# Per-head RMS sums in the attention phase: squares split into high and low F32R parts and summed by two accumulating matmuls

A Trainium2 kernel in raw Bass, reviewed for correctness before it was run.

## The reference

~~~python
import math
import jax, jax.numpy as jnp
from jax import lax
import numpy as np
D_MODEL = 1024
BATCH = 1
SEQ = 512
DEPTH = 2
N_A = DEPTH // 2
N_B = DEPTH - N_A
N_HEADS = 16
HEAD_DIM = D_MODEL // N_HEADS
D_FF = 4 * D_MODEL
CONV_W = 3
Q_BLOCK = 128
N_MOD = 6
EPS = 1e-6
kernel_name = "yoco_shortconv_fox_adaln_trunk"
def rms_norm(x, g):
    xf = x.astype(jnp.float32)
    y = xf * lax.rsqrt(jnp.mean(xf * xf, axis=-1, keepdims=True) + EPS)
    return y.astype(x.dtype) * g
def modulate(h, shift, scale):
    return h * (1 + scale[:, None, :]) + shift[:, None, :]
def short_conv_mixer(h, w_in, conv_w, w_out):
    d = h.shape[-1]
    u = h @ w_in
    b_g, c_g, xv = jnp.split(u, 3, axis=-1)
    z = c_g * xv
    zc = lax.conv_general_dilated(
        z, conv_w[:, None, :],
        window_strides=(1,), padding=[(CONV_W - 1, 0)],
        dimension_numbers=("NWC", "WIO", "NWC"),
        feature_group_count=d)
    return (b_g * zc) @ w_out
def squared_relu_mlp(h, w1, w2):
    a = jax.nn.relu(h @ w1)
    return (a * a) @ w2
def shared_kv(x, kv_norm_g, w_kv, k_norm_g, w_f, b_f):
    b, s, d = x.shape
    h = rms_norm(x, kv_norm_g)
    k, v = jnp.split(h @ w_kv, 2, axis=-1)
    k = rms_norm(k.reshape(b, s, N_HEADS, HEAD_DIM), k_norm_g)
    v = v.reshape(b, s, N_HEADS, HEAD_DIM)
    log_f = jax.nn.log_sigmoid((h @ w_f + b_f).astype(jnp.float32))
    F = jnp.cumsum(log_f, axis=1)
    return k, v, jnp.transpose(F, (0, 2, 1))
def fox_mixer(h, q_w, q_norm_g, o_w, k, v, F):
    b, s, d = h.shape
    nblk = s // Q_BLOCK
    q = rms_norm((h @ q_w).reshape(b, s, N_HEADS, HEAD_DIM), q_norm_g)
    q_blocks = q.reshape(b, nblk, Q_BLOCK, N_HEADS, HEAD_DIM).transpose(1, 0, 2, 3, 4)
    F_blocks = F.reshape(b, N_HEADS, nblk, Q_BLOCK).transpose(2, 0, 1, 3)
    offsets = jnp.arange(nblk, dtype=jnp.int32) * Q_BLOCK
    key_pos = jnp.arange(s, dtype=jnp.int32)
    scale = 1.0 / math.sqrt(HEAD_DIM)
    def one_block(args):
        qb, Fq, off = args
        logits = jnp.einsum("bqhd,bkhd->bhqk", qb, k).astype(jnp.float32) * scale
        logits = logits + (Fq[..., :, None] - F[..., None, :])
        q_pos = off + jnp.arange(Q_BLOCK, dtype=jnp.int32)
        causal = key_pos[None, :] <= q_pos[:, None]
        logits = jnp.where(causal[None, None], logits, -1e30)
        p = jax.nn.softmax(logits, axis=-1)
        return jnp.einsum("bhqk,bkhd->bqhd", p.astype(v.dtype), v)
    out = lax.map(one_block, (q_blocks, F_blocks, offsets))
    out = out.transpose(1, 0, 2, 3, 4).reshape(b, s, d)
    return out @ o_w
def setup_inputs(seed: int = 0) -> dict:
    key = jax.random.key(seed)
    ks = jax.random.split(key, 24)
    D, H, hd, FF = D_MODEL, N_HEADS, HEAD_DIM, D_FF
    nrm = lambda k, shape, s: jax.random.normal(k, shape, jnp.float32) * s
    gain = lambda k, shape: 1.0 + 0.05 * jax.random.normal(k, shape, jnp.float32)
    return {
        "x": nrm(ks[0], (BATCH, SEQ, D), 1.0),
        "c": nrm(ks[1], (BATCH, D), 1.0),
        "ada_w": nrm(ks[2], (DEPTH, D, N_MOD * D), 0.5 * D ** -0.5),
        "ada_b": nrm(ks[3], (DEPTH, N_MOD * D), 0.1),
        "norm_mix_g": gain(ks[4], (DEPTH, D)),
        "norm_mlp_g": gain(ks[5], (DEPTH, D)),
        "sc_w_in": nrm(ks[6], (N_A, D, 3 * D), D ** -0.5),
        "sc_conv": nrm(ks[7], (N_A, CONV_W, D), CONV_W ** -0.5),
        "sc_w_out": nrm(ks[8], (N_A, D, D), D ** -0.5),
        "kv_norm_g": gain(ks[9], (D,)),
        "w_kv": nrm(ks[10], (D, 2 * D), D ** -0.5),
        "k_norm_g": gain(ks[11], (hd,)),
        "w_f": nrm(ks[12], (D, H), 0.5 * D ** -0.5),
        "b_f": jax.random.uniform(ks[13], (H,), jnp.float32, 1.0, 6.0),
        "q_w": nrm(ks[14], (N_B, D, D), D ** -0.5),
        "q_norm_g": gain(ks[15], (N_B, hd)),
        "o_w": nrm(ks[16], (N_B, D, D), D ** -0.5),
        "mlp_w1": nrm(ks[17], (DEPTH, D, FF), D ** -0.5),
        "mlp_w2": nrm(ks[18], (DEPTH, FF, D), FF ** -0.5),
    }
def reference(x, c, ada_w, ada_b, norm_mix_g, norm_mlp_g, sc_w_in, sc_conv, sc_w_out,
              kv_norm_g, w_kv, k_norm_g, w_f, b_f, q_w, q_norm_g, o_w, mlp_w1, mlp_w2):
    c_act = jax.nn.silu(c)
    k = v = F = None
    for l in range(DEPTH):
        mod = c_act @ ada_w[l] + ada_b[l]
        sh_m, sc_m, g_m, sh_f, sc_f, g_f = jnp.split(mod, N_MOD, axis=-1)
        h = modulate(rms_norm(x, norm_mix_g[l]), sh_m, sc_m)
        if l < N_A:
            y = short_conv_mixer(h, sc_w_in[l], sc_conv[l], sc_w_out[l])
        else:
            i = l - N_A
            y = fox_mixer(h, q_w[i], q_norm_g[i], o_w[i], k, v, F)
        x = x + g_m[:, None, :] * y
        h = modulate(rms_norm(x, norm_mlp_g[l]), sh_f, sc_f)
        x = x + g_f[:, None, :] * squared_relu_mlp(h, mlp_w1[l], mlp_w2[l])
        if l == N_A - 1:
            k, v, F = shared_kv(x, kv_norm_g, w_kv, k_norm_g, w_f, b_f)
    return x
_drawn_inputs = setup_inputs
def setup_inputs(seed=0):
    import zlib
    import numpy as np
    out = dict(_drawn_inputs(seed))
    spreads = {}
    factors = {'kv_norm_g': 8.0, 'k_norm_g': 8.0, 'w_f': 8.0, 'q_norm_g': 8.0}
    for name, (base, spread) in spreads.items():
        noise = np.random.default_rng([zlib.crc32(name.encode()), seed]).standard_normal(out[name].shape)
        drawn = base * np.exp(spread * noise) if base else spread * noise
        out[name] = __import__('jax').numpy.asarray(drawn.astype(out[name].dtype))
    for name, factor in factors.items():
        out[name] = (out[name] * factor).astype(out[name].dtype)
    return out
~~~

## The kernel before

This version passed the check below.

Parts that the change does not touch are left out, as marked.

~~~python
from contextlib import ExitStack
import concourse.bass as bass
from concourse import mybir
F32 = mybir.dt.float32
F32R = mybir.dt.float32r
BF16 = mybir.dt.bfloat16
ALU = mybir.AluOpType
ACT = mybir.ActivationFunctionType
AX_X = mybir.AxisListType.X
P = 128
D = 1024
T = 512
KT = D // P
TT = T // P
FF = 4 * D
CH = FF // D
HEADS = 16
HD = D // HEADS
CONV = 3
NMOD = 6
EPS = 1e-6
MASKED = -1e30
WIN = 0
WOUT = WIN + 3 * KT
MLP0 = WOUT + KT
KVQ = MLP0 + 2 * CH * KT
OUT = KVQ + 3 * KT
MLP1 = OUT + KT
BLOCKS = MLP1 + 2 * CH * KT
GROUP = 4
QUARTERS = 4
X_BANK = [0, 1, 2, 3, 7, 7, 7, 7]
ADA_STEPS = [(0, 1, 2, 3, 4)] + 3 * [tuple(range(KT - 1))]
ADA_DIRECT = [tuple(k for k in range(KT) if k not in steps) for steps in ADA_STEPS]
STEP_NO = {(q, k): n for n, (q, k) in enumerate((q, k) for q in range(QUARTERS) for k in ADA_STEPS[q])}
DIRECT_NO = {(q, k): n for n, (q, k) in enumerate((q, k) for q in range(QUARTERS) for k in ADA_DIRECT[q])}
KVQ_ORDER = [("k", 0), ("v", 0), ("k", 1), ("q", 0), ("q", 1), ("v", 1)]
KVQ_ORDER += [(kind, j) for j in range(2, KT) for kind in "kqv"]
BLOCK_OF = {name: KVQ + n for n, name in enumerate(KVQ_ORDER)}
NORM_ORDER = [(kind, j) for j in range(KT) for kind in "kq"]
NORM_OF = {name: n for n, name in enumerate(NORM_ORDER)}
SQUARE_OF = {name: n for n, name in enumerate(name for name in KVQ_ORDER if name[0] != "v")}
KVQ_BANK = {(kind, j): 1 if kind == "k" else (0, 2)[(kind == "v") ^ j % 2] for kind, j in KVQ_ORDER}
KVQ_BANK["k", 1] = 7
MISC = 3
SUM_BANK = {name: MISC for name in KVQ_ORDER}
SUM_BANK["q", 0] = 5
SUM_BANK.update({("q", j): 7 for j in range(2, KT)})
SQUARE_SLOT = {name: 0 if name == ("q", 0) else 1 for name in KVQ_ORDER}
R_C, R_MIX, R_MLP, R_CONV, R_KV, R_KN, R_QN = 0, 8, 24, 40, 64, 72, 73
ROWS = 74
P_OFF = [P * (qt * (qt + 1) // 2) for qt in range(TT)]
P_COLS = P * TT * (TT + 1) // 2
LOGITS_AT = {0: (4, 0), 1: (4, 2 * P), 2: (5, 0), 3: (6, 0)}
Q_TILES = (3, 2, 1, 0)
PT_AT = {0: 1, 1: 5, 3: 8, 2: 9}
PT_BLOCKS = 11
def yoco_trunk(nc, x_in, c_in, ada_w, ada_b, norm_mix_g, norm_mlp_g, sc_w_in, sc_conv, sc_w_out,
               kv_norm_g, w_kv, k_norm_g, w_f, b_f, q_w, q_norm_g, o_w, mlp_w1, mlp_w2, out):
    top = [-(-nc.sbuf_base // 64) * 64]
    def at(name, shape, dt, offset):
        return nc.alloc_sbuf_tensor_at(name, shape, dt, offset=offset)
    def size(shape, dt):
        n = 2 if dt == BF16 else 4
        for s in shape[1:]:
            n *= s
        return -(-n // 64) * 64
    def new(name, shape, dt):
        offset = top[0]
        top[0] += size(shape, dt)
        return at(name, shape, dt, offset)
    def region(nbytes):
        offset = top[0]
        top[0] += nbytes
        return offset
    def stacked(offset, specs):
        made = []
        for name, shape, dt in specs:
# ... lines 79 to 104 left out
    y_rows, = stacked(region_kv, [("y_rows", [P, KT, TT, P], F32)])
    wf_hi, wf_lo, wf_raw, fg_u, fg_l, fg_f, fg_p = stacked(region_o, [
        ("wf_hi", [P, KT, P], F32R), ("wf_lo", [P, KT, P], F32R), ("wf_raw", [P, KT, HEADS], F32),
        ("fg_u", [HEADS, T], F32), ("fg_l", [HEADS, T], F32),
        ("fg_f", [HEADS, T], F32),
        ("fg_p", [HEADS, T], BF16)])
    f_parts, = stacked(region_o + 2 * size(act3, F32) - size([P, T], F32), [("f_parts", [96, T], F32R)])
    region_w = region(2 * size([P, GROUP, KT, P], F32))
    w_lo, w_hi = stacked(region_w, [("w_lo", [P, GROUP, KT, P], F32R), ("w_hi", [P, GROUP, KT, P], F32R)])
    raw, = stacked(region_w, [("raw", [P, GROUP, KT, P], F32)])
    rms = new("rms", [P, T], F32)
    ssum = new("ssum", [P, T], F32)
    region_qk = region(2 * size([P, 2, T], F32))
    ta, ty = stacked(region_qk, [("ta", [P, 2, T], F32), ("ty", [P, 2, T], F32)])
    qk, = stacked(region_qk, [("qk", [P, 2, 2, T], F32R)])
    early_hi, = stacked(region_qk + size([P, 2, T], F32), [("early_hi", [P, KT, P], F32R)])
    region_tb = region(size([P, 2, T], F32))
    tb, = stacked(region_tb, [("tb", [P, 2, T], F32)])
    early_raw, = stacked(region_tb, [("early_raw", [P, KT, P], F32)])
    tc = new("tc", [P, 2, T], F32)
    tv = new("tv", [P, T], F32)
    ident = new("ident", [P, P], F32)
    ones = new("ones", [P, P], F32)
    ones_head = new("ones_head", [P, P], F32)
    ident_b = new("ident_b", [P, P], BF16)
    mask_b = new("mask_b", [P, P], BF16)
    v_parts = new("v_parts", [P, TT, 4, HD], F32R)
    neg_f = new("neg_f", [96, T], BF16)
    rows_a = new("rows_a", [ROWS, P], F32)
    rows_b = new("rows_b", [2 * NMOD * KT, P], F32)
    cols = new("cols", [P, ROWS], F32)
    ada_bias = new("ada_bias", [P, 2 * NMOD * KT], F32)
    mod = new("mod", [P, 2 * NMOD * KT], F32)
    gains = new("gains", [P, 4, KT], F32)
    c_act = new("c_act", [P, KT], F32)
    c_tmp = new("c_tmp", [P, KT], F32)
    q_gain = new("q_gain", [P, 1], F32)
    k_gain = new("k_gain", [P, 1], F32)
    eps_col = new("eps_col", [P, 1], F32)
    tok = new("tok", [P, 4, TT], F32)
    bf_col = new("bf_col", [HEADS, 1], F32)
    neg_max = new("neg_max", [P, 2 * TT], F32)
# ... lines 147 to 158 left out
    with ExitStack() as ctx:
        bank = [ctx.enter_context(nc.psum_tensor(f"bank{i}", [P, T], F32)) for i in range(8)]
        def sem(name):
            return ctx.enter_context(nc.semaphore(name))
# ... lines 163 to 199 left out
        norm_y = sem("norm_y")
        norm_v = sem("norm_v")
        norm_ok = sem("norm_ok")
        hs_ok = sem("hs_ok")
        hh_ok = sem("hh_ok")
        h_ok = sem("h_ok")
        hi_ok = sem("hi_ok")
        lo_ok = sem("lo_ok")
        pe_done = sem("pe_done")
        bank_free = sem("bank_free")
        conv0 = sem("conv0")
        conv1 = sem("conv1")
        conv2 = sem("conv2")
        pad_ok = sem("pad_ok")
        g_hi_ok = sem("g_hi_ok")
        g_a = sem("g_a")
        g_ok = sem("g_ok")
        hn_sq = sem("hn_sq")
        hn_pe = sem("hn_pe")
        hn_y = sem("hn_y")
        hn_read = sem("hn_read")
        normed = sem("normed")
        v_copied = sem("v_copied")
        k_hi_ok = sem("k_hi_ok")
        k_ok = sem("k_ok")
        v_turned = sem("v_turned")
        v_hi_ok = sem("v_hi_ok")
        v_ok = sem("v_ok")
        wf_hi_ok = sem("wf_hi_ok")
        wf_ok = sem("wf_ok")
        wf_zero = sem("wf_zero")
        fg_pe = sem("fg_pe")
        fg_act = sem("fg_act")
        fg_sum = sem("fg_sum")
        fg_ok = sem("fg_ok")
        pads_ok = sem("pads_ok")
        q_hi_ok = sem("q_hi_ok")
# ... lines 237 to 257 left out
        HALF = [slice(0, T // 2), slice(T // 2, T)]
        ALL = slice(0, T)
        SPLIT = 3
        SQ = [None] + [n * (KT - 1 + SPLIT - 1) for n in range(3)]
        def norm_no(n, half):
            return 2 * n - 1 + half if n else 0
        ADA_ORDER = [0, 2, 1, 3] + list(range(4, 2 * NMOD * KT // 4))
        ADA_GATE, ADA_MLP, ADA_GATE2, ADA_L1, ADA_ALL = 4, 6, 10, 12, 24
        M_MLP0, M_MIX1, M_MLP1 = QUARTERS + 1, QUARTERS + 2, QUARTERS + 3
        C_IDENT, C_EPS, C_ONES, C_IDENT_B, C_MASK, C_HEAD, C_NEG_F = 1, 2, 3, 4, 5, 7, 8
        KEY_MOVES, QUERY_MOVES, PADS = 3, 2, 6
        OWN = [slice(0, HD), slice(HD, P)]
        @block.sync
        def _(sp):
# ... lines 272 to 300 left out
            for half in range(2):
                sp.dma_start(rows_a[R_KN:R_KN + 1, half * HD:(half + 1) * HD],
                             k_norm_g.rearrange("(a n) -> a n", a=1)).then_inc(rows_more, 16)
                sp.dma_start(rows_a[R_QN:R_QN + 1, half * HD:(half + 1) * HD], q_norm_g).then_inc(rows_more, 16)
            sp.dma_start(bf_col[:], b_f.rearrange("(h a) -> h a", a=1)).then_inc(rows_more, 16)
            def ada_pair(s, layer, part, pair):
# ... lines 307 to 350 left out
            def head_keys(j, half):
                own, other, h = OWN[half], OWN[1 - half], 2 * j + half
                sp.wait_ge(k_ok, j + 1)
                if j:
                    sp.wait_ge(s_ok, TT * (h - 1))
                copy(keys[own, :, half, :], qk[own, :, 1, :]).then_inc(keys_in[half], 16)
                copy(keys[other, 0, half, :], qk[own, 0, 1, :]).then_inc(keys_in[half], 16)
                if j == 0:
                    sp.wait_ge(fg_ok, 1)
                    sp.wait_ge(pads_ok, PADS)
                copy(keys[other.start:other.start + 3, 1, half, :], f_parts[h:h + 65:32, :]).then_inc(keys_in[half], 16)
            def head_queries(j, half):
                own, other, h = OWN[half], OWN[1 - half], 2 * j + half
                sp.wait_ge(q_ok, j + 1)
                if j:
                    sp.wait_ge(s_ok, TT * (h - 1))
                copy(queries[own, :, half, :], qk[own, 0:1, 0, :].broadcast_to([HD, 2, T])).then_inc(queries_in[half], 16)
                copy(queries[other, 0, half, :], qk[own, 1, 0, :]).then_inc(queries_in[half], 16)
            def rest_of_pair(j):
                head_keys(j, 1)
# ... lines 371 to 411 left out
        def _(pool):
# ... lines 413 to 416 left out
                pool.wait_ge(pool_step, steps[0])
            counted = {}
            def after(ins, signal):
                counted[signal.name] = counted.get(signal.name, 0) + 1
                ins.then_inc(signal, 1)
                pool.wait_ge(signal, counted[signal.name])
            def diagonal(t):
                link(pool.memset(t[:], 0.0))
                after(pool.affine_select(out=t[:], in_=t[:], compare_op=ALU.not_equal, fill=1.0, base=0,
                                         pattern=[[-1, P]], channel_multiplier=1), consts)
            diagonal(ident)
            after(pool.memset(eps_col[:], EPS), consts)
            after(pool.memset(ones[:], 1.0), consts)
            after(pool.memset(ada_acc[:, 2 * D:], 0.0), acc_zero)
            diagonal(ident_b)
            link(pool.memset(mask_b[:], 0.0))
            after(pool.affine_select(out=mask_b[:], in_=mask_b[:], compare_op=ALU.is_ge, fill=MASKED,
                                     base=0, pattern=[[-1, P]], channel_multiplier=1), consts)
            link(pool.memset(ones_head[:], 0.0))
            for half in range(2):
                own = slice(half * HD, (half + 1) * HD)
                after(pool.memset(ones_head[own, own], 1.0 / HD), consts)
            after(pool.memset(neg_f[:], 0.0), consts)
            for two in range(NMOD // 2):
                pool.wait_ge(ada_turned, 4 * two + 4)
                after(pool.memset(ada_acc[:, two * 2 * D:(two + 1) * 2 * D], 0.0), acc_zero)
            pool.wait_ge(ada_turned, ADA_ALL)
            pool.dma_start(wf_raw[:], w_f.rearrange("(k p) h -> p k h", p=P)).then_inc(wf_loaded, 16)
            after(pool.memset(wf_hi[:].bitcast(F32), 0.0), wf_zero)
            after(pool.memset(wf_lo[:].bitcast(F32), 0.0), wf_zero)
            for half in range(2):
                other, one = OWN[1 - half], OWN[1 - half].start
                after(pool.memset(keys[other, 1, half, :].bitcast(F32), 0.0), pads_ok)
                link(pool.memset(queries[other, 1, half, :].bitcast(F32), 0.0))
                after(pool.memset(queries[one:one + 3, 1, half, :].bitcast(F32), 1.0), pads_ok)
            after(pool.memset(pt_hi[:, 0, :].bitcast(F32), 0.0), pads_ok)
            after(pool.memset(pt_lo[:, 0, :].bitcast(F32), 0.0), pads_ok)
            f = fg_f[:]
            pool.wait_ge(fg_sum, 1)
            link(pool.tensor_copy(neg_f[0:HEADS, :], f))
# ... lines 457 to 462 left out
        def _(pe):
# ... lines 464 to 492 left out
            def norm_sum(n, half):
# ... lines 494 to 498 left out
                pe.wait_ge(sq_half, norm_no(n, half))
                mm(out, ones[:], tb[:, 1 - half, cols], start=False, stop=True).then_inc(norm_pe, 1)
            def last_blocks(b, hi, lo, n, weights=(w_hi, w_lo)):
                blocks = [b - SPLIT + 1 + i for i in range(SPLIT)]
# ... lines 503 to 542 left out
            def ada_turn(first, last):
                for n in range(first, last):
# ... lines 545 to 548 left out
                    t.then_inc(ada_turned, 1)
            pe.wait_ge(consts, C_ONES)
            pe.wait_ge(rows_in, 16 * 3)
            turn(bank[7][:, 0:R_MLP], rows_a[0:R_MLP, :], ident[0:R_MLP, 0:R_MLP]).then_inc(cols_pe, 1)
# ... lines 553 to 597 left out
            Q = [range(2 * q, 2 * q + 2) for q in range(QUARTERS)]
# ... lines 599 to 687 left out
                    pe.wait_ge(bank_free, BLOCKS - KT + j + 1)
                    if j >= 2:
                        pe.wait_ge(y_ok, j - 1)
                    for t in range(TT):
                        v = turn(bank[4 + j % 2][:, t * P:(t + 1) * P], x[:, j, t * P:(t + 1) * P], ident[:])
                    v.then_inc(y_turned, 1)
                return go
            mlp(MLP0, H_MLP0, G_MLP0, 1, False)
            pe.wait_ge(ada_red, ADA_ALL)
            last_blocks(KVQ - 1, g_hi, g_lo, 2)
            EARLY, LATE = range(0, KT // 2), range(KT // 2, KT)
            def kvq(kind, j, tiles, ready=None, cols=ALL):
                b = BLOCK_OF[kind, j]
                hi, lo = (g_hi, g_lo) if kind == "q" else (h_hi, h_lo)
                last = part_of(b, b % GROUP, bank[KVQ_BANK[kind, j]], hi, lo, tiles, ready, cols)
                if tiles[-1] == KT - 1:
                    last.then_inc(pe_done, 1)
            def head_sum(kind, j):
                pe.wait_ge(hn_sq, SQUARE_OF[kind, j] + 1)
                mm(bank[SUM_BANK[kind, j]][:], ones_head[:], tb[:, SQUARE_SLOT[kind, j], :], start=True,
                   stop=True).then_inc(hn_pe, 1)
            def v_turn(j):
                pe.wait_ge(v_copied, j + 1)
                for t in range(TT):
                    v = turn(bank[MISC][:, t * P:(t + 1) * P], tb[:, 0, t * P:(t + 1) * P], ident[:])
                v.then_inc(v_turned, 1)
            def logits(h):
                half = h % 2
                if h:
                    pe.wait_ge(pt_ok, 3 * h)
                for qt in Q_TILES:
                    at_bank, c0 = LOGITS_AT[qt]
                    c0 += qt * P
                    mm(bank[at_bank][:, c0:c0 + P], ident_b[:], mask_b[:], start=(qt > 0), stop=False,
                       skip_group_check=True)
                pe.wait_ge(keys_in[half], 16 * KEY_MOVES * (h // 2 + 1))
                pe.wait_ge(queries_in[half], 16 * QUERY_MOVES * (h // 2 + 1))
                for qt in Q_TILES:
                    n = max((qt + 1) * P, 2 * P)
# ... lines 727 to 730 left out
                    mm(o, queries[:, 1, half, q_cols], keys[:, 1, half, 0:n], start=False, stop=True,
                       skip_group_check=True).then_inc(s_ok, 1)
            def turn_probs(h):
                pe.wait_ge(p_ok, h + 1)
# ... lines 735 to 742 left out
            def output(h):
# ... lines 744 to 749 left out
                def prob_t(t, kt):
                    return (t[:, PT_AT[kt]:PT_AT[kt] + TT - kt, :] if kt < 3
                            else t[:, 0:PT_AT[3] + 1:PT_AT[3], :])
                def add(kt, t, start=False, stop=False):
                    return mm(bank[7][:, min(kt, 2) * P:T], v_parts[:, kt, first:first + 2, :], prob_t(t, kt),
                              start=start, stop=stop, skip_group_check=True)
# ... lines 756 to 760 left out
                last.then_inc(pv_ok, 1)
            pe.wait_ge(consts, C_NEG_F)
            pe.wait_ge(bank_free, KVQ - 3)
            first_blocks(H_KV, [(bank[0], lambda k: wf_hi[:, k, :], lambda k: wf_lo[:, k, :], fg_pe, (wf_ok, 1)),
# ... lines 765 to 772 left out
            kvq("q", 0, EARLY, lambda k: pe.wait_ge(h_ok, H_Q + k + 1))
            pe.wait_ge(hn_read, NORM_OF["k", 0] + 1)
            v_turn(0)
            kvq("q", 0, LATE, lambda k: pe.wait_ge(h_ok, H_Q + k + 1))
# ... lines 777 to 781 left out
            kvq("q", 1, range(5, KT))
            pe.wait_ge(normed, NORM_OF["q", 0] + 1)
            kvq("v", 1, range(0, 3))
            pe.wait_ge(hn_read, NORM_OF["k", 1] + 1)
            head_sum("q", 1)
            kvq("v", 1, range(3, 4))
# ... lines 788 to 796 left out
            logits(1)
            pe.wait_ge(normed, NORM_OF["k", 1] + 1)
            output(0)
            kvq("k", 2, range(5, KT))
# ... lines 801 to 803 left out
            kvq("q", 2, range(2, 5))
            pe.wait_ge(hn_read, NORM_OF["q", 1] + 1)
            head_sum("k", 2)
            kvq("q", 2, range(5, 6))
            for i in range(1, KT - 1):
# ... lines 809 to 811 left out
                kvq("q", nxt, range(6, KT))
                pe.wait_ge(normed, NORM_OF["q", i] + 1)
                kvq("v", nxt, range(0, 3))
                pe.wait_ge(hn_read, NORM_OF["k", nxt] + 1)
                v_turn(i)
                kvq("v", nxt, range(3, 4))
# ... lines 818 to 822 left out
                kvq("v", nxt, range(6, KT))
                pe.wait_ge(normed, NORM_OF["k", nxt] + 1)
                if nxt < KT - 1:
                    kvq("k", nxt + 1, range(0, 3))
                else:
                    project(1, range(0, 2))
                logits(2 * i + 1)
                pe.wait_ge(hn_read, NORM_OF["q", nxt] + 1)
                output(2 * i)
                if nxt < KT - 1:
# ... lines 833 to 873 left out
        def _(act):
# ... lines 875 to 880 left out
            def split(g, jj, beside=0):
                g, jj = g + jj // GROUP, jj % GROUP
                act.wait_ge(raw_in[jj], 16 * g + (16 - 16 * beside))
                go(w_hi[:, jj, :, :], raw[:, jj, :, :], ACT.Copy).then_inc(hi_ok, 1)
            def split_out(s):
                act.wait_ge(out_raw_in[s], 16)
# ... lines 887 to 911 left out
            def half_square(n, half, i, b):
# ... lines 913 to 919 left out
                s = (i + 1 + half) % 2
                go(tb[:, s, HALF[half]], x[:, j, HALF[half]], ACT.Square).then_inc(sq_ok if i < SPLIT - 1 else sq_half, 1)
            def norm_in_halves(n, b, base, shift):
                half_square(n, 0, SPLIT - 1, b)
# ... lines 924 to 946 left out
            for t in range(1, TT):
                token_square(t)
            act.wait_ge(consts, C_EPS)
            act.wait_ge(ms_ok, TT)
            link(go(tok[:, 1, :], tok[:, 0, :], ACT.Ln, bias=eps_col[:], scale=1.0 / D))
            go(tok[:, 1, :], tok[:, 1, :], ACT.Exp, scale=-0.5).then_inc(norm_y, 1)
            act.wait_ge(inv_ok, 1)
            for t in range(2, TT):
                go(x_unit[:, t, :], x_rows[:, t, :], ACT.Copy, scale=tok[:, 3, t:t + 1]).then_inc(unit_rest_ok, 1)
            def first_tile(j):
                act.wait_ge(unit_turned, j + 1)
# ... lines 958 to 962 left out
                act.wait_ge(hs_ok, H_MIX0 + j + 1)
                go(h_hi[:, j, :], hs_slot(j, ALL), ACT.Copy).then_inc(hh_ok, 1)
            def x_tile(j):
                act.wait_ge(x_turned, j + 1)
                go(x[:, j, :], bank[X_BANK[j]][:], ACT.Copy).then_inc(x_ok, 1)
            def split_early():
                act.wait_ge(raw_in[0], 32)
                go(early_hi[:], early_raw[:], ACT.Copy).then_inc(hi_ok, 1)
            split(0, 0)
            for j in range(5):
# ... lines 973 to 990 left out
            def step_cg(g, jj, j):
                act.wait_ge(pe_done, 4 * g + jj + 1)
                go(z[:, bass.ds(j, 1), CONV - 1:] if not isinstance(j, int) else z[:, j:j + 1, CONV - 1:],
                   bank[jj][:].rearrange("p (a t) -> p a t", a=1), ACT.Copy).then_inc(bank_free, 1)
                if j >= 2:
                    split(g, jj + 3)
            def step_xv(g, jj, j):
                split(g, jj + 3)
            def step_bg(g, jj, j):
# ... lines 1000 to 1003 left out
                act.wait_ge(bank_free, 4 * g + jj + 1)
                go(tile3(g_hi, j), tb[:, jj % 2, :], ACT.Copy).then_inc(g_hi_ok, 1)
                split(g, jj + 3)
            groups(WIN // GROUP, 2, step_cg, True)
# ... lines 1008 to 1018 left out
            def into_stream(first, n):
# ... lines 1020 to 1030 left out
                if n == 2:
                    act.wait_ge(wf_loaded, 16)
                    act.wait_ge(wf_zero, 2)
                    go(wf_hi[:, :, 0:HEADS], wf_raw[:], ACT.Copy).then_inc(wf_hi_ok, 1)
            into_stream(WOUT, 1)
            act.wait_ge(mod_ok, M_MLP0)
            norm_in_halves(1, WOUT + KT - 1, H_MLP0, lambda j: mcol(0, 3, j))
            def mlp(first, g_base, final):
# ... lines 1039 to 1055 left out
                def y_tile(j):
                    act.wait_ge(y_turned, j + 1)
                    go(y_rows[:, j, :, :], bank[4 + j % 2][:].rearrange("p (t f) -> p t f", f=P),
                       ACT.Copy).then_inc(y_ok, 1)
                g0 = first // GROUP
                with act.Fori(0, CH - 1) as c:
# ... lines 1062 to 1073 left out
            def forget_gate():
                act.wait_ge(fg_pe, 1)
                go(fg_u[:], bank[0][0:HEADS, :], ACT.Identity, bias=bf_col[:]).then_inc(fg_act, 1)
                link(go(fg_l[:], bank[0][0:HEADS, :], ACT.Abs, bias=bf_col[:]))
                link(go(fg_l[:], fg_l[:], ACT.Exp, scale=-1.0))
                go(fg_l[:], fg_l[:], ACT.Ln, bias=ones[0:HEADS, 0:1]).then_inc(fg_act, 1)
            def after_block(kind, j):
                b = BLOCK_OF[kind, j] + 3
                split(b // GROUP, b % GROUP)
            def head_square(kind, j):
                act.wait_ge(pe_done, BLOCK_OF[kind, j] + 1)
                if (kind, j) == ("q", 0):
                    act.wait_ge(v_turned, 1)
                elif (kind, j) == ("k", 1):
                    act.wait_ge(hn_pe, NORM_OF["k", 0] + 1)
                elif j:
                    act.wait_ge(hn_pe, NORM_OF[kind, j])
                go(tb[:, SQUARE_SLOT[kind, j], :], bank[KVQ_BANK[kind, j]][:], ACT.Square).then_inc(hn_sq, 1)
            def root_of(kind):
                return (tc[:, 0, :], ty[:, 0, :]) if kind == "q" else (tv[:], ty[:, 1, :])
            def head_root(kind, j):
                act.wait_ge(hn_pe, NORM_OF[kind, j] + 1)
                if j:
                    moves, moved = (QUERY_MOVES, queries_in) if kind == "q" else (KEY_MOVES, keys_in)
                    for half in range(2):
                        act.wait_ge(moved[half], 16 * moves * j)
                half_y2, y = root_of(kind)
                link(go(y, bank[SUM_BANK[kind, j]][:], ACT.Ln, bias=eps_col[:]))
                link(go(y, y, ACT.Exp, scale=-0.5))
                go(half_y2, y, ACT.Square, scale=0.5 ** 0.5).then_inc(hn_y, 1)
            def high(kind, j):
                act.wait_ge(normed, NORM_OF[kind, j] + 1)
                n = "qk".index(kind)
                go(qk[:, 0, n, :], ty[:, n, :], ACT.Copy).then_inc(k_hi_ok if n else q_hi_ok, 1)
            def v_copy(j):
                act.wait_ge(pe_done, BLOCK_OF["v", j] + 1)
                if j == 1:
                    act.wait_ge(hn_pe, NORM_OF["q", 0] + 1)
                if j:
                    act.wait_ge(v_turned, j)
                go(tb[:, 0, :], bank[KVQ_BANK["v", j]][:], ACT.Copy).then_inc(v_copied, 1)
            def v_high(j):
                act.wait_ge(v_turned, j + 1)
                if j:
                    act.wait_ge(pv_ok, 2 * j)
                go(v_parts[:, :, 0::3, :], bank[MISC][:].rearrange("p (t a f) -> p t a f", a=2, f=HD),
                   ACT.Copy).then_inc(v_hi_ok, 1)
            def exponentials(h, first=0, last=TT):
                for i, qt in list(enumerate(Q_TILES))[first:last]:
# ... lines 1123 to 1131 left out
            def probs_high(h):
                for i in range(3):
# ... lines 1134 to 1137 left out
                    go(pt_hi[:, first:first + n, :],
                       bank[4 + i][:, 0:n * P].rearrange("p (b c) -> p b c", c=P),
                       ACT.Copy).then_inc(pt_hi_ok, 1)
            def out_high(h):
                own, other = OWN[h % 2], OWN[1 - h % 2]
                act.wait_ge(pv_ok, h + 1)
                if h >= 2:
                    act.wait_ge(o_ok, h - 1)
                go(o_hi[own, h // 2, :], bank[7][own, :], ACT.Copy).then_inc(o_hi_ok, 1)
                go(rms[own, :], bank[7][other, :], ACT.Copy).then_inc(o_rest_ok, 1)
            act.wait_ge(norm_pe, norm_no(2, 1))
            act.wait_ge(mod_ok, M_MIX1)
# ... lines 1150 to 1223 left out
        def _(dve):
# ... lines 1225 to 1230 left out
            def split(g, jj):
                g, jj = g + jj // GROUP, jj % GROUP
                dve.wait_ge(hi_ok, 4 * g + jj + 1)
                tt(w_lo[:, jj, :, :], raw[:, jj, :, :], w_hi[:, jj, :, :], ALU.subtract).then_inc(lo_ok, 1)
            def split_out(s):
                dve.wait_ge(hi_ok, OUT + GROUP + s + 1)
                tt(out_lo[:, s, :, :], out_raw[:, s, :, :], out_hi[:, s, :, :], ALU.subtract).then_inc(lo_ok, 1)
            def groups(first, n, step, written_out=False, j0=0):
                if written_out:
                    for j in range(n * GROUP):
# ... lines 1241 to 1245 left out
            def add_square(m, s):
                dve.wait_ge(sq_ok, m + 1)
                dve.wait_ge(ss_ok, m)
                tt(ssum[:], ssum[:], tb[:, s, :], ALU.add).then_inc(ss_ok, 1)
            def refine_start(dst, y):
                link(stt(out=dst, in0=y, scalar=-0.5, in1=y, op0=ALU.mult, op1=ALU.mult))
# ... lines 1252 to 1428 left out
            def step_xv(g, jj, j):
# ... lines 1430 to 1432 left out
                z_t = z[:, bass.ds(j, 1), CONV - 1:]
                tt(z_t, bank[jj][:].rearrange("p (a t) -> p a t", a=1), z_t, ALU.mult).then_inc(bank_free, 1)
                split(g, jj + 3)
            def step_bg(g, jj, j):
# ... lines 1437 to 1445 left out
                dve.wait_ge(conv2, j + 1)
                tt(tb[:, s, :], bank[jj][:], ta[:, s, :], ALU.mult).then_inc(bank_free, 1)
                ada_step(g, jj, j, 4)
                dve.wait_ge(g_hi_ok, j + 1)
                dve.wait_ge(bank_free, 4 * g + jj + 1)
                tt(tile3(g_lo, j), tb[:, s, :], tile3(g_hi, j), ALU.subtract).then_inc(g_ok, 1)
                split(g, jj + 3)
            groups(WIN // GROUP, 2, step_cg, True)
# ... lines 1454 to 1470 left out
            def into_stream(first, n, layer, part, before_second_group=None):
# ... lines 1472 to 1490 left out
                if n == 2:
                    dve.wait_ge(wf_hi_ok, 1)
                    tt(wf_lo[:, :, 0:HEADS], wf_raw[:], wf_hi[:, :, 0:HEADS], ALU.subtract).then_inc(wf_ok, 1)
            def mlp_gain():
                ada_reduce(ADA_MLP, ADA_GATE2)
# ... lines 1496 to 1499 left out
            def mlp(layer, first, g_base, final):
                def step_up(c, ada):
                    def step(g, jj, j):
                        s = jj % 2
                        dve.wait_ge(bank_free, 4 * g + jj + 1)
                        tt(tb[:, s, :], ta[:, s, :], ta[:, s, :], ALU.mult).then_inc(g_a, 1)
                        dve.wait_ge(g_a, KT * c + j + (g_base - KT + 1))
                        dve.wait_ge(g_hi_ok, KT * c + j + (g_base + 1))
                        tt(tile3(g_lo, j), tb[:, s, :], tile3(g_hi, j), ALU.subtract).then_inc(g_ok, 1)
                        split(g, jj + 3)
                        if ada:
# ... lines 1511 to 1547 left out
            norm_in_halves(2, KVQ - 1, H_KV, 0, 5, lambda j: cols[:, R_KV + j:R_KV + j + 1], None)
            def after_block(kind, j):
                b = BLOCK_OF[kind, j] + 3
                split(b // GROUP, b % GROUP)
            def root_of(kind):
                return (tc[:, 0, :], ty[:, 0, :]) if kind == "q" else (tv[:], ty[:, 1, :])
            def head_norm(kind, j):
                half_y2, y = root_of(kind)
                n = NORM_OF[kind, j]
                dve.wait_ge(hn_y, n + 1)
                if n:
                    dve.wait_ge(normed, n)
                stt(out=ssum[:], in0=bank[SUM_BANK[kind, j]][:], scalar=EPS, in1=half_y2, op0=ALU.add,
                    op1=ALU.mult).then_inc(hn_read, 1)
                dve.wait_ge(hn_read, n + 1)
                link(stt(out=ssum[:], in0=ssum[:], scalar=1.5, in1=y, op0=ALU.subtract, op1=ALU.mult))
                stt(out=y, in0=bank[KVQ_BANK[kind, j]][:], scalar=q_gain[:] if kind == "q" else k_gain[:],
                    in1=ssum[:], op0=ALU.mult, op1=ALU.mult).then_inc(normed, 1)
            def low(kind, j):
                n = "qk".index(kind)
                dve.wait_ge(k_hi_ok if n else q_hi_ok, j + 1)
                tt(qk[:, 1, n, :], ty[:, n, :], qk[:, 0, n, :], ALU.subtract).then_inc(k_ok if n else q_ok, 1)
            def v_low(j):
                dve.wait_ge(v_hi_ok, j + 1)
                tt(v_parts[:, :, 1:3, :], bank[MISC][:].rearrange("p (t a f) -> p t a f", a=2, f=HD),
                   v_parts[:, :, 0::3, :], ALU.subtract).then_inc(v_ok, 1)
            def maxima(h):
                for i, qt in enumerate(Q_TILES):
                    s = TT * (h % 2) + i
                    at_bank, c0 = LOGITS_AT[qt]
                    dve.wait_ge(s_ok, TT * h + (i + 1 if i < 2 else TT))
                    if h >= 2 and i == 0:
                        dve.wait_ge(exp_ok, TT * (h - 1))
                    nc.vector.tensor_reduce(neg_max[:, s:s + 1], bank[at_bank][:, c0:c0 + (qt + 1) * P], AX_X,
                                            ALU.max, negate=True).then_inc(max_ok, 1)
            def normalize(h):
                for first in (0, 2):
# ... lines 1585 to 1593 left out
            def probs_low(h):
                for i in range(3):
                    dve.wait_ge(pt_hi_ok, 3 * h + i + 1)
                    first, n = ((1, 4), (5, 4), (9, 2))[i]
                    tt(pt_lo[:, first:first + n, :],
                       bank[4 + i][:, 0:n * P].rearrange("p (b c) -> p b c", c=P),
                       pt_hi[:, first:first + n, :], ALU.subtract).then_inc(pt_ok, 1)
            def out_low(h):
                own = OWN[h % 2]
                dve.wait_ge(o_hi_ok, h + 1)
                tt(o_lo[own, h // 2, :], bank[7][own, :], o_hi[own, h // 2, :], ALU.subtract).then_inc(o_own_ok, 1)
                dve.wait_ge(o_rest_ok, h + 1)
                dve.wait_ge(o_own_ok, h + 1)
                tt(o_lo[own, h // 2, :], o_lo[own, h // 2, :], rms[own, :], ALU.add).then_inc(o_ok, 1)
            make_h(H_Q, 2, lambda j: mcol(1, 0, j), g_hi, g_lo, 0, KT // 2)
            after_block("k", 0)
            make_h(H_Q, 2, lambda j: mcol(1, 0, j), g_hi, g_lo, KT // 2, KT)
            dve.wait_ge(fg_act, 2)
            link(ts(fg_u[:], fg_u[:], 0.0, None, ALU.min))
            nc.vector.tensor_tensor_scan(fg_f[:], fg_l[:], fg_u[:], 0.0, ALU.add, ALU.subtract).then_inc(fg_sum, 1)
            head_norm("k", 0)
            after_block("v", 0)
            low("k", 0)
            v_low(0)
            head_norm("q", 0)
            low("q", 0)
            after_block("k", 1)
            after_block("q", 0)
            head_norm("k", 1)
            after_block("q", 1)
            maxima(0)
            normalize(0)
            head_norm("q", 1)
            low("k", 1)
            probs_low(0)
            after_block("v", 1)
            low("q", 1)
            maxima(1)
            normalize(1)
            out_low(0)
            probs_low(1)
            after_block("k", 2)
            for i in range(1, KT - 1):
                nxt = i + 1
                maxima(2 * i)
                head_norm("k", nxt)
                normalize(2 * i)
                out_low(2 * i - 1)
                low("k", nxt)
                v_low(i)
                probs_low(2 * i)
                after_block("q", nxt)
                head_norm("q", nxt)
                maxima(2 * i + 1)
                low("q", nxt)
                normalize(2 * i + 1)
                out_low(2 * i)
                probs_low(2 * i + 1)
                after_block("v", nxt)
                if nxt < KT - 1:
                    after_block("k", nxt + 1)
            maxima(HEADS - 2)
            normalize(HEADS - 2)
            split(OUT // GROUP, 3)
            out_low(HEADS - 3)
            v_low(KT - 1)
            probs_low(HEADS - 2)
            split_out(0)
            maxima(HEADS - 1)
            normalize(HEADS - 1)
            out_low(HEADS - 2)
            probs_low(HEADS - 1)
            split_out(1)
            out_low(HEADS - 1)
            dve.wait_ge(normed, 2 * KT)
            dve.wait_ge(v_copied, KT)
# ... lines 1670 to 1674 left out
_INS = ["x", "c", "ada_w", "ada_b", "norm_mix_g", "norm_mlp_g", "sc_w_in", "sc_conv", "sc_w_out",
        "kv_norm_g", "w_kv", "k_norm_g", "w_f", "b_f", "q_w", "q_norm_g", "o_w", "mlp_w1", "mlp_w2"]
def kernel(**inputs):
# ... lines 1678 to 1682 left out
    for name in _INS:
        a = np.ascontiguousarray(inputs[name])
        arrays[f"in_{name}"] = a
        args.append(nc.dram_tensor(f"in_{name}", a.shape, mybir.dt.from_np(a.dtype), kind="ExternalInput").ap())
    out = nc.dram_tensor("out", arrays["in_x"].shape, F32, kind="ExternalOutput").ap()
# ... lines 1688 to 1691 left out
~~~

## The change

The per-head sums of squares of k and q were one plain fp32 matmul against `ones_head`. For all but the first three blocks, ScalarE now also rounds the square into `sq_hi`, and VectorE forms the remainder `sq_lo` in place. TensorE adds both parts with two F32R matmuls in one PSUM group, which should cost less tensor time at almost the same precision. The new tiles reuse the free half of `tc` and the square's own slot in `tb`, and two semaphores, `hn_hi` and `hn_lo`, order the three engines.

~~~diff
--- before.py
+++ after.py
@@ -46,8 +46,10 @@
 SUM_BANK = {name: MISC for name in KVQ_ORDER}
 SUM_BANK["q", 0] = 5
 SUM_BANK.update({("q", j): 7 for j in range(2, KT)})
 SQUARE_SLOT = {name: 0 if name == ("q", 0) else 1 for name in KVQ_ORDER}
+WHOLE_SQUARES = (("k", 0), ("q", 0), ("k", 1))
+PARTS_OF = {name: n for n, name in enumerate(name for name in NORM_ORDER if name not in WHOLE_SQUARES)}
 R_C, R_MIX, R_MLP, R_CONV, R_KV, R_KN, R_QN = 0, 8, 24, 40, 64, 72, 73
 ROWS = 74
 P_OFF = [P * (qt * (qt + 1) // 2) for qt in range(TT)]
 P_COLS = P * TT * (TT + 1) // 2
@@ -119,14 +121,17 @@
     qk, = stacked(region_qk, [("qk", [P, 2, 2, T], F32R)])
     early_hi, = stacked(region_qk + size([P, 2, T], F32), [("early_hi", [P, KT, P], F32R)])
     region_tb = region(size([P, 2, T], F32))
     tb, = stacked(region_tb, [("tb", [P, 2, T], F32)])
+    sq_lo, = stacked(region_tb + size([P, T], F32), [("sq_lo", [P, T], F32R)])
     early_raw, = stacked(region_tb, [("early_raw", [P, KT, P], F32)])
-    tc = new("tc", [P, 2, T], F32)
+    region_tc = region(size([P, 2, T], F32))
+    tc, = stacked(region_tc, [("tc", [P, 2, T], F32)])
+    sq_hi, = stacked(region_tc + size([P, T], F32), [("sq_hi", [P, T], F32R)])
     tv = new("tv", [P, T], F32)
     ident = new("ident", [P, P], F32)
     ones = new("ones", [P, P], F32)
-    ones_head = new("ones_head", [P, P], F32)
+    ones_head = new("ones_head", [P, P], F32R)
     ident_b = new("ident_b", [P, P], BF16)
     mask_b = new("mask_b", [P, P], BF16)
     v_parts = new("v_parts", [P, TT, 4, HD], F32R)
     neg_f = new("neg_f", [96, T], BF16)
@@ -214,8 +219,10 @@
         g_hi_ok = sem("g_hi_ok")
         g_a = sem("g_a")
         g_ok = sem("g_ok")
         hn_sq = sem("hn_sq")
+        hn_hi = sem("hn_hi")
+        hn_lo = sem("hn_lo")
         hn_pe = sem("hn_pe")
         hn_y = sem("hn_y")
         hn_read = sem("hn_read")
         normed = sem("normed")
@@ -431,12 +438,12 @@
             diagonal(ident_b)
             link(pool.memset(mask_b[:], 0.0))
             after(pool.affine_select(out=mask_b[:], in_=mask_b[:], compare_op=ALU.is_ge, fill=MASKED,
                                      base=0, pattern=[[-1, P]], channel_multiplier=1), consts)
-            link(pool.memset(ones_head[:], 0.0))
+            link(pool.memset(ones_head[:].bitcast(F32), 0.0))
             for half in range(2):
                 own = slice(half * HD, (half + 1) * HD)
-                after(pool.memset(ones_head[own, own], 1.0 / HD), consts)
+                after(pool.memset(ones_head[own, own].bitcast(F32), 1.0 / HD), consts)
             after(pool.memset(neg_f[:], 0.0), consts)
             for two in range(NMOD // 2):
                 pool.wait_ge(ada_turned, 4 * two + 4)
                 after(pool.memset(ada_acc[:, two * 2 * D:(two + 1) * 2 * D], 0.0), acc_zero)
@@ -702,11 +709,17 @@
                 last = part_of(b, b % GROUP, bank[KVQ_BANK[kind, j]], hi, lo, tiles, ready, cols)
                 if tiles[-1] == KT - 1:
                     last.then_inc(pe_done, 1)
             def head_sum(kind, j):
-                pe.wait_ge(hn_sq, SQUARE_OF[kind, j] + 1)
-                mm(bank[SUM_BANK[kind, j]][:], ones_head[:], tb[:, SQUARE_SLOT[kind, j], :], start=True,
-                   stop=True).then_inc(hn_pe, 1)
+                out = bank[SUM_BANK[kind, j]][:]
+                if (kind, j) in WHOLE_SQUARES:
+                    pe.wait_ge(hn_sq, SQUARE_OF[kind, j] + 1)
+                    mm(out, ones_head[:].bitcast(F32), tb[:, SQUARE_SLOT[kind, j], :], start=True, stop=True).then_inc(hn_pe, 1)
+                else:
+                    pe.wait_ge(hn_hi, PARTS_OF[kind, j] + 1)
+                    mm(out, ones_head[:], sq_hi[:], start=True, stop=False)
+                    pe.wait_ge(hn_lo, PARTS_OF[kind, j] + 1)
+                    mm(out, ones_head[:], sq_lo[:], start=False, stop=True).then_inc(hn_pe, 1)
             def v_turn(j):
                 pe.wait_ge(v_copied, j + 1)
                 for t in range(TT):
                     v = turn(bank[MISC][:, t * P:(t + 1) * P], tb[:, 0, t * P:(t + 1) * P], ident[:])
@@ -1088,8 +1101,12 @@
                     act.wait_ge(hn_pe, NORM_OF["k", 0] + 1)
                 elif j:
                     act.wait_ge(hn_pe, NORM_OF[kind, j])
                 go(tb[:, SQUARE_SLOT[kind, j], :], bank[KVQ_BANK[kind, j]][:], ACT.Square).then_inc(hn_sq, 1)
+                if (kind, j) not in WHOLE_SQUARES:
+                    act.wait_ge(hn_sq, SQUARE_OF[kind, j] + 1)
+                    act.wait_ge(hn_pe, NORM_OF[kind, j])
+                    go(sq_hi[:], tb[:, SQUARE_SLOT[kind, j], :], ACT.Copy).then_inc(hn_hi, 1)
             def root_of(kind):
                 return (tc[:, 0, :], ty[:, 0, :]) if kind == "q" else (tv[:], ty[:, 1, :])
             def head_root(kind, j):
                 act.wait_ge(hn_pe, NORM_OF[kind, j] + 1)
@@ -1562,8 +1579,11 @@
                 dve.wait_ge(hn_read, n + 1)
                 link(stt(out=ssum[:], in0=ssum[:], scalar=1.5, in1=y, op0=ALU.subtract, op1=ALU.mult))
                 stt(out=y, in0=bank[KVQ_BANK[kind, j]][:], scalar=q_gain[:] if kind == "q" else k_gain[:],
                     in1=ssum[:], op0=ALU.mult, op1=ALU.mult).then_inc(normed, 1)
+            def square_low(kind, j):
+                dve.wait_ge(hn_hi, PARTS_OF[kind, j] + 1)
+                tt(sq_lo[:], tb[:, 1, :], sq_hi[:], ALU.subtract).then_inc(hn_lo, 1)
             def low(kind, j):
                 n = "qk".index(kind)
                 dve.wait_ge(k_hi_ok if n else q_hi_ok, j + 1)
                 tt(qk[:, 1, n, :], ty[:, n, :], qk[:, 0, n, :], ALU.subtract).then_inc(k_ok if n else q_ok, 1)
@@ -1619,8 +1639,9 @@
             low("q", 0)
             after_block("k", 1)
             after_block("q", 0)
             head_norm("k", 1)
+            square_low("q", 1)
             after_block("q", 1)
             maxima(0)
             normalize(0)
             head_norm("q", 1)
@@ -1630,16 +1651,18 @@
             low("q", 1)
             maxima(1)
             normalize(1)
             out_low(0)
+            square_low("k", 2)
             probs_low(1)
             after_block("k", 2)
             for i in range(1, KT - 1):
                 nxt = i + 1
                 maxima(2 * i)
                 head_norm("k", nxt)
                 normalize(2 * i)
                 out_low(2 * i - 1)
+                square_low("q", nxt)
                 low("k", nxt)
                 v_low(i)
                 probs_low(2 * i)
                 after_block("q", nxt)
@@ -1647,8 +1670,10 @@
                 maxima(2 * i + 1)
                 low("q", nxt)
                 normalize(2 * i + 1)
                 out_low(2 * i)
+                if nxt < KT - 1:
+                    square_low("k", nxt + 1)
                 probs_low(2 * i + 1)
                 after_block("v", nxt)
                 if nxt < KT - 1:
                     after_block("k", nxt + 1)
~~~

## The check

The check is the build for the chip, then a run in the instruction-level simulator with its race detector on. The run must end, and the outputs must be finite and agree with the reference within bounds. The ways it can end:

A. it passes
B. a data race: two accesses to the same memory (SBUF, PSUM or DRAM) that nothing orders, a PSUM bank conflict among them
C. a semaphore race: a wait that different increments can meet, or an increment or clear that is not ordered with a wait and can change what the wait sees
D. deadlock or hang: instructions wait on each other for ever, whether the build finds the cycle, the simulator stops, or the run times out
E. NaN or inf turns up in an output or on the way
F. wrong values: finite, but they differ from the reference by more than the check allows
G. a read of memory that was never written or still holds another tile's data, or an access out of bounds
H. the build refuses the kernel: no space, an operand or instruction that the hardware rules do not allow, or a check of the builder such as low-precision accumulation
I. the chip stops the program with an error

## The review, before the run

**Counts.**
- `NORM_ORDER` has 16 names. Removing k0, q0 and k1 leaves 13, numbered q1=0, k2=1, q2=2, k3=3 and so on.
- VectorE calls `square_low` for q1 and k2 before the loop, then q2..q7 (six) and k3..k7 (five) inside it. That is 13, in the same order.
- At i=6 the guard `if nxt < KT - 1` skips the missing k8.
- `hn_hi` rises only on ScalarE and `hn_lo` only on VectorE, so no wait can be met by a different increment.

**`tb[:, 1, :]` / `sq_lo` (same bytes).**
- ScalarE squares, waits on its own `hn_sq`, then copies to `sq_hi` with `hn_hi`.
- VectorE waits `hn_hi` before its in-place subtract, so both the square and ScalarE's read are finished.
- TensorE waits `hn_lo` before reading `sq_lo`.
- The next square waits `hn_pe >= NORM_OF[kind, j]`. That increment sits on the low matmul, so it covers the in-place write and both matmul reads.
- For q1 the wait is `hn_pe >= 3`, after k1's whole-square sum has read the slot.
- `v_copy` and `v_turn` use slot 0.

**`sq_hi` on `tc[:, 1, :]`.**
- The visible attention code uses only `tc[:, 0, :]`, in `root_of`.
- `tc` was a plain `new` tile, so no older overlay was declared on its region.
- If `make_h` used this half, its `h_ok` signals reach TensorE through the q0 block, before `hn_pe` reaches 3.
- Reuse across blocks is closed by the same `hn_pe` chain. After q7, VectorE waits `normed` 16.

**PSUM.** The sum banks are unchanged. `start=True, stop=False` then `start=False, stop=True` run with only a wait between them, so no other group's start intervenes. Per the Trainium skill's "PSUM — Partial Sum Buffer", only the first matmul clears the written bits and the second adds. Readers still wait for `hn_pe`, directly or through `hn_y`.

**Deadlock: the least trusted place.** `head_sum` now waits for VectorE in the middle of its group, so `square_low` must not sit behind work that needs a later TensorE step.
- q1: TensorE already waited `hn_read` 3, which comes from `head_norm("k", 1)`. `square_low` follows directly, and `head_square("q", 1)` was already required.
- q nxt, from q2: the sum overwrites bank 7, which `output(2i-1)` used. So `out_low(2i-1)` already had to read bank 7 first, and `square_low` is the next VectorE operation after it.
- k2 and k nxt+1: `square_low` follows `normalize(2i+1)` and `out_low(2i)`. Their matmuls, `logits(2i+1)` and `output(2i)`, precede the sum on TensorE. `probs_low(2i+1)`, which the next `logits` needs, comes after it.
- A cycle would follow if ScalarE ran `head_root` of that k before `out_high(2i)`. ScalarE's sequence is left out, but VectorE's order argues against this.
- `low("k", nxt)` is now delayed until q nxt's block is done. That block's weights were split one round earlier, so the weight queue should not close a loop.

**Types and build.**
- `ones_head` is F32R and is written through `.bitcast(F32)`, as `wf_hi` and the ones in `queries` already are. Zero and 1/64 are powers-of-two cases that rounding leaves exact.
- The whole-square path bitcasts `ones_head` back, so both operands are F32. The split path has F32R on both sides.
- `region(size(...))` keeps the SBUF layout unchanged.
- Two more semaphores are few against the 256 on the core ("Trainium Architecture — The Big Picture"), of which some are reserved.

**Uninitialised reads.** All of `ones_head` is zeroed before its two blocks are filled, and TensorE waits `C_NEG_F`, which is later. `sq_hi` and `sq_lo` are written in full width.

**Numerics.** The weights are exact and the remainder is kept, so the error is only the rounding of `sq_lo`. Even with gains of 8 on both q and k, this is the split the kernel already relies on for its other F32R matmuls.

Chances: A 86, B 3, C 1, D 5, E 1, F 2, G 0, H 2, I 0.

Forecast: A

## The result

The version passed the check.

## An earlier try

An earlier version of this change deadlocked:

~~~text
DeadlockException: Deadlock detected!
simulate(): machine quiescent with 12 timeline(s) still parked — deadlock:
  core 0 I-11024: parked on SemWait { wait: SyncWait { sync_type: semaphore, id: 96, ant_name: Some("barrier_Pool_Activation_PE_DVE_SP_gather"), wait_mode: sem_ge_imm, wait_value: Some(4), wait_reg: None }, receive_overhead_ns: 8 }
  core 0 I-3706: parked on DeviceAcquire { device: Engine { engine: PE, component: WAIT_STAGE }, role: OTHER, parts: DeviceParts { mask: 65535, mode: 0 } }
  core 0 I-3706: parked on SemWait { wait: SyncWait { sync_type: semaphore, id: 179, ant_name: Some("hn_sq"), wait_mode: sem_ge_imm, wait_value: Some(3), wait_reg: None }, receive_overhead_ns: 29 }
  core 0 I-3708: parked on DeviceAcquire { device: Engine { engine: PE, component: WAIT_STAGE }, role: OTHER, parts: DeviceParts { mask: 65535, mode: 0 } }
  core 0 I-7263: parked on SemWait { wait: SyncWait { sync_type: semaphore, id: 182, ant_name: Some("hn_pe"), wait_mode: sem_ge_imm, wait_value: Some(2), wait_reg: None }, receive_overhead_ns: 8 }
[cut]
~~~

From that version to this one:

~~~diff
--- before.py
+++ after.py
@@ -41,19 +41,19 @@
 NORM_OF = {name: n for n, name in enumerate(NORM_ORDER)}
 SQUARE_OF = {name: n for n, name in enumerate(name for name in KVQ_ORDER if name[0] != "v")}
 KVQ_BANK = {(kind, j): 1 if kind == "k" else (0, 2)[(kind == "v") ^ j % 2] for kind, j in KVQ_ORDER}
 KVQ_BANK["k", 1] = 7
 MISC = 3
 SUM_BANK = {name: MISC for name in KVQ_ORDER}
 SUM_BANK["q", 0] = 5
 SUM_BANK.update({("q", j): 7 for j in range(2, KT)})
 SQUARE_SLOT = {name: 0 if name == ("q", 0) else 1 for name in KVQ_ORDER}
-WHOLE_SQUARES = (("k", 0), ("q", 0))
+WHOLE_SQUARES = (("k", 0), ("q", 0), ("k", 1))
 PARTS_OF = {name: n for n, name in enumerate(name for name in NORM_ORDER if name not in WHOLE_SQUARES)}
 R_C, R_MIX, R_MLP, R_CONV, R_KV, R_KN, R_QN = 0, 8, 24, 40, 64, 72, 73
 ROWS = 74
 P_OFF = [P * (qt * (qt + 1) // 2) for qt in range(TT)]
 P_COLS = P * TT * (TT + 1) // 2
 LOGITS_AT = {0: (4, 0), 1: (4, 2 * P), 2: (5, 0), 3: (6, 0)}
 Q_TILES = (3, 2, 1, 0)
 PT_AT = {0: 1, 1: 5, 3: 8, 2: 9}
 PT_BLOCKS = 11
@@ -124,21 +124,19 @@
     tb, = stacked(region_tb, [("tb", [P, 2, T], F32)])
     sq_lo, = stacked(region_tb + size([P, T], F32), [("sq_lo", [P, T], F32R)])
     early_raw, = stacked(region_tb, [("early_raw", [P, KT, P], F32)])
     region_tc = region(size([P, 2, T], F32))
     tc, = stacked(region_tc, [("tc", [P, 2, T], F32)])
     sq_hi, = stacked(region_tc + size([P, T], F32), [("sq_hi", [P, T], F32R)])
     tv = new("tv", [P, T], F32)
     ident = new("ident", [P, P], F32)
     ones = new("ones", [P, P], F32)
-    region_ones = region(size([P, P], F32))
-    ones_head, = stacked(region_ones, [("ones_head", [P, P], F32)])
-    ones_head_r, = stacked(region_ones, [("ones_head_r", [P, P], F32R)])
+    ones_head = new("ones_head", [P, P], F32R)
     ident_b = new("ident_b", [P, P], BF16)
     mask_b = new("mask_b", [P, P], BF16)
     v_parts = new("v_parts", [P, TT, 4, HD], F32R)
     neg_f = new("neg_f", [96, T], BF16)
     rows_a = new("rows_a", [ROWS, P], F32)
     rows_b = new("rows_b", [2 * NMOD * KT, P], F32)
     cols = new("cols", [P, ROWS], F32)
     ada_bias = new("ada_bias", [P, 2 * NMOD * KT], F32)
     mod = new("mod", [P, 2 * NMOD * KT], F32)
@@ -435,22 +433,22 @@
                                          pattern=[[-1, P]], channel_multiplier=1), consts)
             diagonal(ident)
             after(pool.memset(eps_col[:], EPS), consts)
             after(pool.memset(ones[:], 1.0), consts)
             after(pool.memset(ada_acc[:, 2 * D:], 0.0), acc_zero)
             diagonal(ident_b)
             link(pool.memset(mask_b[:], 0.0))
             after(pool.affine_select(out=mask_b[:], in_=mask_b[:], compare_op=ALU.is_ge, fill=MASKED,
                                      base=0, pattern=[[-1, P]], channel_multiplier=1), consts)
-            link(pool.memset(ones_head[:], 0.0))
+            link(pool.memset(ones_head[:].bitcast(F32), 0.0))
             for half in range(2):
                 own = slice(half * HD, (half + 1) * HD)
-                after(pool.memset(ones_head[own, own], 1.0 / HD), consts)
+                after(pool.memset(ones_head[own, own].bitcast(F32), 1.0 / HD), consts)
             after(pool.memset(neg_f[:], 0.0), consts)
             for two in range(NMOD // 2):
                 pool.wait_ge(ada_turned, 4 * two + 4)
                 after(pool.memset(ada_acc[:, two * 2 * D:(two + 1) * 2 * D], 0.0), acc_zero)
             pool.wait_ge(ada_turned, ADA_ALL)
             pool.dma_start(wf_raw[:], w_f.rearrange("(k p) h -> p k h", p=P)).then_inc(wf_loaded, 16)
             after(pool.memset(wf_hi[:].bitcast(F32), 0.0), wf_zero)
             after(pool.memset(wf_lo[:].bitcast(F32), 0.0), wf_zero)
             for half in range(2):
@@ -709,24 +707,24 @@
                 b = BLOCK_OF[kind, j]
                 hi, lo = (g_hi, g_lo) if kind == "q" else (h_hi, h_lo)
                 last = part_of(b, b % GROUP, bank[KVQ_BANK[kind, j]], hi, lo, tiles, ready, cols)
                 if tiles[-1] == KT - 1:
                     last.then_inc(pe_done, 1)
             def head_sum(kind, j):
                 out = bank[SUM_BANK[kind, j]][:]
                 if (kind, j) in WHOLE_SQUARES:
                     pe.wait_ge(hn_sq, SQUARE_OF[kind, j] + 1)
-                    mm(out, ones_head[:], tb[:, SQUARE_SLOT[kind, j], :], start=True, stop=True).then_inc(hn_pe, 1)
+                    mm(out, ones_head[:].bitcast(F32), tb[:, SQUARE_SLOT[kind, j], :], start=True, stop=True).then_inc(hn_pe, 1)
                 else:
                     pe.wait_ge(hn_hi, PARTS_OF[kind, j] + 1)
-                    mm(out, ones_head_r[:], sq_hi[:], start=True, stop=False)
+                    mm(out, ones_head[:], sq_hi[:], start=True, stop=False)
                     pe.wait_ge(hn_lo, PARTS_OF[kind, j] + 1)
-                    mm(out, ones_head_r[:], sq_lo[:], start=False, stop=True).then_inc(hn_pe, 1)
+                    mm(out, ones_head[:], sq_lo[:], start=False, stop=True).then_inc(hn_pe, 1)
             def v_turn(j):
                 pe.wait_ge(v_copied, j + 1)
                 for t in range(TT):
                     v = turn(bank[MISC][:, t * P:(t + 1) * P], tb[:, 0, t * P:(t + 1) * P], ident[:])
                 v.then_inc(v_turned, 1)
             def logits(h):
                 half = h % 2
                 if h:
                     pe.wait_ge(pt_ok, 3 * h)
@@ -1631,19 +1629,18 @@
             after_block("k", 0)
             make_h(H_Q, 2, lambda j: mcol(1, 0, j), g_hi, g_lo, KT // 2, KT)
             dve.wait_ge(fg_act, 2)
             link(ts(fg_u[:], fg_u[:], 0.0, None, ALU.min))
             nc.vector.tensor_tensor_scan(fg_f[:], fg_l[:], fg_u[:], 0.0, ALU.add, ALU.subtract).then_inc(fg_sum, 1)
             head_norm("k", 0)
             after_block("v", 0)
             low("k", 0)
             v_low(0)
-            square_low("k", 1)
             head_norm("q", 0)
             low("q", 0)
             after_block("k", 1)
             after_block("q", 0)
             head_norm("k", 1)
             square_low("q", 1)
             after_block("q", 1)
             maxima(0)
             normalize(0)
~~~

## Which parts matter

Each of these was run through the same check:

- the change without its part at lines 435 to 708 (from `link(pool.memset(ones_head[:], 0.0))`) of the kernel before: was refused by the build ("AssertionError: memset: ap has dtype dt.float32r, which MEMSET cannot write (the compiler back end fails NEFF generation with NCC_IXCG864, an ISA check); memset a float32 bitcast of the access pattern instead, ap.bitcast(dt.float32), which fills it with the constant's float32 bits (a float32r matmul truncates the low 12 mantissa bits of whatever the tile holds) /   line 1707, in kernel: yoco_trunk(nc, *args, out) /   line 418, in yoco_trunk: @block.gpsimd")

## Why

**The new wait on ScalarE is what the earlier try settles.** In `head_square` the copy to `sq_hi` waits `act.wait_ge(hn_pe, NORM_OF[kind, j])`. For all 13 split blocks, `elif j:` has already made the square wait for that same value (q1: 3, k2: 4, and so on). The second wait therefore adds nothing that could block.

k1 is different. Its square waits only for `NORM_OF["k", 0] + 1`, which is 1. A copy for k1 would wait for `NORM_OF["k", 1]`, which is 2, and that is q0's sum.

The earlier version split k1. The order of the two sides was as follows.
- On ScalarE, `SQUARE_OF` numbers k0=0, k1=1, q0=2, so k1's copy stands before q0's square. ScalarE's call sequence is left out; this order follows from the numbering.
- On TensorE, `head_sum("q", 0)` stands before `head_sum("k", 1)`, by `NORM_ORDER`.

So ScalarE, at k1's copy, waited for `hn_pe` 2, which only q0's sum raises. TensorE, at q0's sum, waited for `hn_sq` 3, which only q0's square raises, and that square was queued behind the copy. The report shows both: I-3706 on PE parked on `hn_sq` with value 3, and I-7263 parked on `hn_pe` with value 2. The engine of I-7263 is not printed. `head_root("q", 0)` also waits for 2, but it needs q0's square first, and that would have let `hn_sq` reach 3. `v_copy(1)` waits for 2 as well, but only after `pe_done` for v1's block, which TensorE starts after waiting for q0's `normed`.

This version adds k1 to `WHOLE_SQUARES` and drops `square_low("k", 1)`. It also merges the two `ones_head` tiles. These edits were not run separately; the trace points to the first.

**VectorE's order.** For a split block `head_sum` now needs `hn_lo`. `head_norm("q", 1)` needs `hn_y`, which needs q1's sum, so `square_low("q", 1)` must come before it, and it does. Placed after it, VectorE would wait for itself (not run). For k2 and later, the passing run shows that the positions close no cycle.

**`tb[:, 1, :]`, which is also `sq_lo`.**
- ScalarE waits for its own `hn_sq` before copying. The Trainium skill's VectorE page ("VectorE: DVE Perf Modes") warns that a following instruction on the same engine, with no semaphore between, can read stale data.
- VectorE subtracts in place only after `hn_hi`, so ScalarE's read is done.
- TensorE reads `sq_lo` only after `hn_lo`.
- `hn_pe` is on the second matmul, so the next square cannot overwrite either part early. On the first matmul its increment would not by itself show that `sq_lo` was read (not run).

**`PARTS_OF` counts.** Thirteen copies, thirteen `square_low` calls and thirteen split sums follow one order, q1, k2, q2 to k7, q7. Without `if nxt < KT - 1`, the last trip would look up k8, which has no entry (not run).

**PSUM.** `start=True, stop=False` then `start=False, stop=True` form one group in the same bank, with only a wait between them.

**F32R constant.** The run without lines 435 to 708 was refused: "memset: ap has dtype dt.float32r, which MEMSET cannot write". So the `.bitcast(F32)` on the memsets is required. The build stopped there, so that run says nothing about the bitcast in `head_sum`. The same message says a float32r matmul truncates the low 12 mantissa bits; 0 and 1/64 survive that.

**Not settled.** The pass shows that the error is within bounds, not how large it is. Any earlier uses of `tc[:, 1, :]` go through lines left out; that they do not clash rests on the clean race detector. No speed gain is shown.

## On a chip

No chip run is shown. How the hardware rounds ScalarE's copy into `sq_hi`, and so how much `sq_lo` recovers, rests on the simulator and on the code's existing use of the same split for `w_hi` and `w_lo`. Whether two F32R matmuls and two extra elementwise steps are faster than one fp32 matmul is also open.

## The review in hindsight

The forecast was right. The counts, the `tb` slot chain and the check that each `square_low` precedes the work depending on its sum carried it, and deadlock was rightly named as the least trusted place.

There is one real gap. The deadlock section traced where VectorE's `square_low` stands and what it delays. Another new blocking point, `act.wait_ge(hn_pe, NORM_OF[kind, j])` on ScalarE, was treated purely as protection: "Reuse across blocks is closed by the same `hn_pe` chain." Whether that wait could itself stall ScalarE was not asked, and that is where the earlier try hung.

The visible code closes it. For every split block the wait repeats the one made under `elif j:`. The branch for `("k", 1)` waits for less, and `WHOLE_SQUARES` keeps that block out. Noticing this would also have explained why k1 is on the list.

The review left one ScalarE ordering open, `head_root` against `out_high`, and said why: ScalarE's sequence is not printed. That was fair.

## What to carry to other kernels

When one step becomes several across engines, trace each new wait as a possible blocker as well as a guard: find the instruction that raises the value and check that neither it nor anything it waits for, on any engine, is queued behind the wait. Compare the new wait with those the same engine has already made. Where it repeats an earlier wait on a semaphore that only counts up, it adds no blocking; where one trip had a weaker special case, that trip is the suspect, and in the earlier try it deadlocked. When a tile becomes float32r, memset its constants through a float32 bitcast, because the build refuses a memset on it directly, and check that each constant survives the truncation of the low 12 mantissa bits that the message describes.
